# A change to a kernel

A Trainium2 kernel in raw Bass. Each change is traced through the code before it is run; then its result is given, and at the end why.

## The inputs

From the reference program:

~~~python
D_MODEL = 2048
BATCH = 1
SEQ = 256
DEPTH = 2
D_MIX = D_MODEL
HEAD_DIM = 128
N_HEADS_A = 8
N_HEADS_B = 8
D_A = N_HEADS_A * HEAD_DIM
D_B = N_HEADS_B * HEAD_DIM
IDX_HEADS = 16
IDX_DIM = 64
TOPK_MAX = 256
Q_BLOCK = 128
RET_CHUNK = 128
N_BUCKETS = 32
MAX_EXACT = 16
MAX_DISTANCE = 128
ROPE_BASE = 10000.0
EPS = 1e-6
IN_SIZES = (D_A, HEAD_DIM, HEAD_DIM, D_A, IDX_HEADS * IDX_DIM, IDX_DIM, IDX_HEADS, D_B, D_B, D_B, D_B)
N_IN = 2 * D_A + 2 * HEAD_DIM + IDX_HEADS * IDX_DIM + IDX_DIM + IDX_HEADS + 4 * D_B
DEPTH_2 = 1
PLE_DIM = 256
D_CONV = D_MODEL // 2
CONV_K = 3
D_REC = D_MODEL // 2
HG_HEAD_DIM = 128
HG_HEADS = D_REC // HG_HEAD_DIM
HG_VDIM = D_REC // HG_HEADS
CHUNK = 64
LB_FLOOR = 1e-30
IN_SPLITS = [D_CONV, D_CONV, D_CONV, D_CONV,
             D_REC, D_REC, D_REC, D_REC,
             D_MODEL, D_MODEL]
IN_COLS = sum(IN_SPLITS)
_drawn_inputs = setup_inputs
def setup_inputs(seed=0):
    out = dict(first_inputs(seed))
    for name, value in second_inputs(seed + 1).items():
        if name != "x":
            out[name + "_2"] = value
    return out
def setup_inputs(seed=0):
    import zlib
    import numpy as np
    out = dict(_drawn_inputs(seed))
    spreads = {}
    factors = {'q_norm_gain': 8.0,
     'k_norm_gain': 8.0,
     'ret_norm_gain': 4.968,
     'norm_mix_g_2': 4.236,
     'hg_norm_g_2': 64.0,
     'ple_norm_g_2': 64.0,
     'final_norm_g_2': 7.743,
     'p_2': 8.0,
     'w_ple_gate_2': 8.0,
     'w_ple_proj_2': 8.0}
    for name, (base, spread) in spreads.items():
        noise = np.random.default_rng([zlib.crc32(name.encode()), seed]).standard_normal(out[name].shape)
        drawn = base * np.exp(spread * noise) if base else spread * noise
        out[name] = __import__('jax').numpy.asarray(drawn.astype(out[name].dtype))
    for name, factor in factors.items():
        out[name] = (out[name] * factor).astype(out[name].dtype)
    return out
~~~

## The kernel

This version passes the check below. Parts that the changes do not touch are left out, as marked.

~~~python
from contextlib import ExitStack, contextmanager
import math
import numpy as np
import concourse.bass as bass
from concourse import mybir
F32 = mybir.dt.float32
F32R = mybir.dt.float32r
BF16 = mybir.dt.bfloat16
I32 = mybir.dt.int32
U8 = mybir.dt.uint8
ALU = mybir.AluOpType
ACT = mybir.ActivationFunctionType
AX = mybir.AxisListType.X
ds = bass.ds
P = 128
D = 2048
S = 256
M = S // P
KT = D // P
DEPTH = 2
HD = 128
NH = 8
# ... lines 23 to 45 left out
C_ID = 0
C_MASK = C_ID + P
# ... lines 48 to 56 left out
V1 = {"b_mod": (0, 96), "norm_gain": (96, 32)}
# ... lines 58 to 64 left out
KPG = P // NB
# ... lines 66 to 102 left out
class Seen:
    def __init__(self, eng, sem, start=0):
        self.eng, self.sem, self.n, self.i, self.per, self.base = eng, sem, start, None, 0, 0
    def next(self, more=1):
        self.n += more
        return self.n + self.base if self.i is None else self.i * self.per + (self.base + self.n)
    def skip(self, n):
        self.n += n
    def ahead(self, n):
        v = self.next(n)
        self.n -= n
        return v
@contextmanager
def loop(eng, turns, per):
    with eng.Fori(0, turns) as i:
        for s, n in per.items():
            s.i, s.per, s.base, s.n = i, n, s.n, 0
        yield i
        for s, n in per.items():
# ... lines 122 to 125 left out
def build(nc, x, c, positions, rel_bias, norm_gain, w_mod, b_mod, w_in, q_norm_gain, k_norm_gain, ret_norm_gain,
# ... lines 127 to 129 left out
    with ctx:
# ... lines 131 to 144 left out
        vcol = sb("vcol", [P, P + NV2])
        modc = sb("modc", [P, DEPTH * 48])
# ... lines 147 to 156 left out
        ident = kst[:, C_ID:C_ID + P]
        maskt = kst[:, C_MASK:C_MASK + 2 * P]
        eps = kst[:, C_EPS:C_EPS + 1]
        ones = kst[:, C_MASK + P:C_MASK + P + 1]
# ... lines 161 to 184 left out
        def v1(n, i=0, k=1):
            return vcol[:, V1[n][0] + i:V1[n][0] + i + k]
        def v2(n, i=0, k=1):
            return vcol[:, P + V2[n][0] + i:P + V2[n][0] + i + k]
# ... lines 189 to 216 left out
        def level_views(dst, src, levels_of=range(LEVELS)):
            for n in levels_of:
                h = 64 >> n
                dv, sv = (a.rearrange("p (n two t) -> p n two t", two=2, t=h) for a in (dst[:, n, :], src))
                yield (n, (dv[:, :, 0, :], sv[:, :, 0, :]), (dv[:, :, 1, :], sv[:, :, 1, :]),
                       sv[:, :, 0, h - 1:h].broadcast_to([P, S // (2 * h), h]))
        def of_layer(l):
            return lambda k: (one(acol, l * KT + k), one(modc, l * 48 + k))
# ... lines 225 to 229 left out
        tps = ctx.enter_context(nc.psum_tensor("tps", [P, 2, CH], F32))
        sps = ctx.enter_context(nc.psum_tensor("sps", [P, 2, CH], F32))
# ... lines 232 to 258 left out
        mod_summed = sem("mod_summed")
        mod_ready = sem("mod_ready")
        mod_taken = sem("mod_taken")
# ... lines 262 to 363 left out
        p_hi = sem("p_hi")
        p_lo = sem("p_lo")
# ... lines 366 to 394 left out
            return (wb2 if j < 2 else wa2)[:, 4 * (j % 2):4 * (j % 2) + 4, ds(col, n)]
        REC, GATES = 4096, 8192
        W2_PARTS = [(REC, 2), (REC + 1024, 4), (REC + 3072, 2), (GATES, 8)]
        CG, BG, XA, ZA = 0, 1024, 2048, 3072
        CONV_PAIRS = [(CG, BG), (XA, ZA), (CG + CH, XA + CH), (BG + CH, ZA + CH)]
        def slots_of_chunks():
            plan, item, piece = [{}, {}], 0, 8 * 4
            for l in range(DEPTH):
                for k in range(0 if l else FRONT, NCH + 5):
                    rows, mods = [], {}
                    for j in range(4):
                        rows.append(item % RAW)
                        item += 1
                        if 2 * j + 1 in PIECES[l].get(k, ()):
                            mods[2 * j + 1] = piece // 8, piece % 8, item % RAW
                            item, piece = item + 1, piece + 1
                    plan[l][k] = rows, mods
# ... lines 412 to 433 stand in the diff
        @block.sync
        def _(sp):
            free = Seen(sp, raw_read)
            def mod_pair(i, j):
                slot = (10 * i + j) % RAW
                sp.wait_ge(raw_read, free.next(2))
                for b in range(2):
                    sp.dma_start(raw[:, slot, :, :].rearrange("p (k a) n -> p k a n", a=2)[:, :, b, :],
                                 wm[0][:, 2 * j:2 * j + 2, b * D + i * CH:b * D + (i + 1) * CH])\
                      .then_inc(raw_landed[slot], 16)
            def vector_rows(name, ap, done):
                o, k = V2[name]
                sp.dma_start(xn[o:o + k, 0, 0, :], ap.rearrange("l (k p) -> (l k) p", p=P)).then_inc(done, 16)
            sp.dma_start(kst[:, :], consts).then_inc(s_const, 16)
            vector_rows("c", c, s_c)
            for j in range(2):
                mod_pair(0, j)
            sp.dma_start(xres[:, :, :], x_rows).then_inc(s_x, 16)
            sp.dma_start(vcol[0:96, 0:P], b_mod.rearrange("l (k p) -> (l k) p", p=P)).then_inc(s_vec, 16)
            sp.dma_start(vcol[96:128, 0:P], norm_gain.rearrange("l (k p) -> (l k) p", p=P)).then_inc(s_vec, 16)
# ... lines 454 to 461 left out
            def pieces(src, col, n, width=CH, kts=4):
                for j in range(RAW):
                    sp.wait_ge(raw_read, free.next(2))
                    sp.dma_start(raw[:, j, 0:kts, 0:width], src(j, col, width)).then_inc(raw_landed[j], 16)
            def land_pair(slot, src):
                sp.wait_ge(raw_read, free.next(2))
                sp.dma_start(raw[:, slot, :, :].rearrange("p (k a) n -> p k (a n)", a=2), src).then_inc(raw_landed[slot], 16)
            def land(slot, src, width=CH):
                sp.wait_ge(raw_read, free.next(2))
                sp.dma_start(raw[:, slot, :, 0:width], src).then_inc(raw_landed[slot], 16)
# ... lines 472 to 509 left out
        def _(pe):
            pe.sem_inc(split_used, SPL)
            pe.sem_inc(turned, 2)
            pe.sem_inc(mod_summed, 2)
# ... lines 514 to 519 left out
            def layer_pair(p):
# ... lines 521 to 524 left out
                for e in range(2):
                    for m in range(M):
                        o, col = e * S + m * P, (2 * p + e) * P
                        tr = pe.transpose(tps[:, p % 2, o:o + P], xl[:, m, col:col + P], ident)
                    tr.then_inc(turned, 1)
            def layer_ready(x):
                if x < 6:
                    layer_pair(x + 2)
                if x < 8:
                    t_lo.skip(2)
                    pe.wait_ge(turn_lo, t_lo.ahead(2))
            def gemm(turns, halves, group, width=CH, side=None, side_per=None, at=None,
# ... lines 537 to 539 left out
                def last_by_rows(n):
                    buf = (n // group + base) % 2
                    for m in range(M):
                        for x, (slot, kts) in enumerate(halves[n:]):
                            if m == 0:
                                pe.wait_ge(raw_read, lo.next(reads))
                            for u, kt in enumerate(kts):
# ... lines 547 to 550 left out
                                mm = pe.matmul(o, lo_m, w_hi[:, slot, u, 0:width], start=False,
                                               stop=x == 3 and u == len(kts) - 1)
                            if m == 1:
                                mm.then_inc(split_used, 1)
                        if m == 0:
                            mm.then_inc(first_rows, 1)
                def body(t, first):
                    for x, (slot, kts) in enumerate(halves):
# ... lines 559 to 561 left out
                            continue
                        buf = (x // group + base) % 2
                        if ready and first:
                            ready(x)
                        if x % group == 0:
                            pe.wait_ge(acc_taken, taken.next())
                        pe.wait_ge(raw_read, lo.next(reads))
                        for u, kt in enumerate(kts):
                            for m in range(M):
                                hi_m, lo_m = (a[:, kt, m * P:(m + 1) * P] for a in (ht_hi, ht_lo))
                                start, stop = x % group == 0 and u == 0, x % group == group - 1 and u == len(kts) - 1
                                o = acc[:, buf, m, 0:width]
                                pe.matmul(o, hi_m, w_hi[:, slot, u, 0:width], start=start, stop=False)
                                pe.matmul(o, hi_m, w_lo[:, slot, u, 0:width], start=False, stop=False)
                                mm = pe.matmul(o, lo_m, w_hi[:, slot, u, 0:width], start=False, stop=stop)
                        mm.then_inc(split_used, 1)
                        if at:
                            l, k = at[0], at[1] + x // 8
# ... lines 580 to 591 stand in the diff
                if turns == 1:
                    body(0, True)
                elif side:
                    body(0, True)
                    with loop(pe, turns - 1, {**per, **(side_per or {})}) as i:
                        body(i + 1, False)
                else:
                    with loop(pe, turns, per) as i:
                        body(i, False)
            def chunk_halves(n):
                return [(h % SPL, (2 * h, 2 * h + 1)) for h in range(8)] * n
            early = [0]
            def early_pair(p, source, wait):
                if p == 0:
                    early[0] = t_lo.n
                wait(p)
                for e in range(2):
                    pe.wait_ge(turn_lo, t_lo.ahead(0))
                    for m in range(M):
                        o = e * S + m * P
                        tr = pe.transpose(tps[:, p % 2, o:o + P], source(2 * p + e, m), ident)
                tr.then_inc(turned, 2)
                t_lo.skip(2)
            def early_side(at, source, wait):
                def side(t, x, first):
                    if at < x <= at + 6:
                        early_pair(x - at - 1, source, wait)
                return side
            def late_side(source, wait):
                def side(t, x, first):
                    if x == 3 or x == 4:
                        early_pair(x + 3, source, wait)
                return side
            def early_ready(x):
                if x < 8:
                    pe.wait_ge(turn_lo, early[0] + 2 * x + 4)
            def x_columns(k, m):
                return xres[:, m, k * P:(k + 1) * P]
            pe.wait_ge(s_const, 16)
            pe.wait_ge(s_c, 16)
# ... lines 632 to 646 stand in the diff
                w, g0 = (S, 2 * n) if n < 16 else (P, 4 * (n - 16))
                b_t = bucket_b[:, 0:S] if n < 16 else bucket_b[:, S:S + P]
                for e in range(CH // w):
                    at = P * (g0 + e)
                    mm = pe.matmul(key_cols[:, e * w:(e + 1) * w], key_pick[:, at:at + P], b_t, start=True, stop=True)
                mm.then_inc(keys_spread, 1)
            def look_up(n):
                if n % 4 == 0 and n:
                    pe.wait_ge(bias_ready, n // 4)
                pe.wait_ge(onehot_ready, n + 1)
                w = S if n < 16 else P
                for e in range(CH // w):
                    for m in range(w // P):
                        c = (n % 4 * (CH // w) + e) * KPG * NH + m * S
                        mm = pe.matmul(bias_cols[:, c:c + KPG * NH], onehot[:, n % 2, e * w + m * P:e * w + (m + 1) * P],
                                       rb_diag, start=True, stop=True)
                mm.then_inc(onehot_used, 1)
# ... lines 664 to 676 left out
            def pair_sums():
                pe.wait_ge(mod_taken, m_taken.next())
                m_taken.skip(1)
                pe.wait_ge(mod_ready, m_ready.next())
                for b in range(2):
                    for j in range(4):
                        mm = pe.matmul(tps[:, 1, 4 * b + j:4 * b + j + 1], macc[:, b, 0, j * P:(j + 1) * P], ones,
                                       start=True, stop=True)
                mm.then_inc(mod_summed, 2)
            def turn_rows(k):
# ... lines 687 to 689 left out
                for e in range(2):
                    for m in range(M):
                        o = e * S + m * P
                        tr = pe.transpose(tps[:, 0, o:o + P], xs[:, m, (k + e) * P:(k + e + 1) * P], ident)
                tr.then_inc(xt_turned, 1)
            def quarter_half(i, g, h):
                if g == 0:
                    t_lo.skip(2)
                    pe.wait_ge(turn_lo, t_lo.ahead(2))
                pe.wait_ge(raw_read, lo.next())
                slot = 2 * g + h
                for u in range(2):
                    kt = 4 * i + 2 * h + u
                    for m in range(M):
# ... lines 704 to 707 left out
                        mm = pe.matmul(o, lo_m, w_hi[:, slot, u, :], start=False, stop=kt == KT - 1)
                mm.then_inc(split_used, 1)
# ... lines 710 to 713 left out
            pe.transpose(tps[:, 0, 0:P], vcol[:, 0:P], ident)
            pe.transpose(tps[:, 0, P:P + NV2], xn[0:NV2, 0, 0, :], ident[0:NV2, 0:NV2]).then_inc(vec_turned, 1)
# ... lines 716 to 738 left out
            def index_queries(g):
                for b in range(2):
                    for m in range(M):
                        o = QI + (2 * g + b) * P
                        tr = pe.transpose(tps[:, 0, b * S + m * P:b * S + (m + 1) * P], proj[:, m, o:o + P], ident)
                tr.then_inc(qi_turned, 1)
            def index_dots(b):
                for e in range(2):
                    pe.wait_ge(dots_used, dots.next())
                    r = slice(64 * e, 64 * e + 64)
                    pe.matmul(sps[:, e, 0:P], qt[r, b, 0:P], kit[r, 0:P], start=True, stop=True)
                    pe.matmul(sps[:, e, P:P + S], qt[r, b, P:S], kit[r, :], start=True,
                              stop=True).then_inc(dots_ready, 1)
            def index_start(t, x, first):
                if x == 12:
                    pe.wait_ge(acc_taken, taken.ahead(1))
                    pe.wait_ge(k_ready, kr.next())
                    for m in range(M):
                        tr = pe.transpose(tps[:, 0, m * P:(m + 1) * P], xn[:, 0, m, :], ident)
                    tr.then_inc(k_turned, 1)
                if x == 14:
                    pe.wait_ge(kt_ready, ktt.next())
                    index_queries(0)
            def index(t, x, first):
                if x % 2 == 0:
                    k = x // 2
                    if k % 2 == 0:
                        pe.wait_ge(qit_ready, qit.next())
                    index_dots(k % 2)
                    if k % 2 and k < 7:
# ... lines 769 to 774 stand in the diff
                    gate_columns(l)
                if x == 10:
                    if l == 0:
                        pe.wait_ge(gate_rows, gt.next())
                    pe.wait_ge(k_ready, kr.next())
                    for m in range(M):
                        tr = pe.transpose(tps[:, 0, S + m * P:S + (m + 1) * P], xn[:, 1, m, :], ident)
                    tr.then_inc(k_turned, 1)
            def heads(t, x, first):
                if first and x == 0:
                    pe.wait_ge(kt_ready, ktt.next())
                    pe.wait_ge(mod_taken, m_taken.ahead(1))
                if x % 8 == 5:
                    pe.wait_ge(mod_taken, m_taken.ahead(1))
                if t == 2 and x == 3:
                    gate_columns(1)
                if t == 2 and x == 5:
                    pe.wait_ge(gate_rows, gt.next())
                for b in range(2):
                    if x % 8 == 0:
                        pe.wait_ge(qn_ready, qn.next())
                        for m in range(M):
                            tr = pe.transpose(tps[:, b, m * P:(m + 1) * P], xn[:, b, m, :], ident)
                        tr.then_inc(qn_turned, 1)
# ... lines 799 to 804 left out
                    if x % 8 == 5:
                        pe.wait_ge(probs_ready, prb.next())
                        for n in range(3):
                            tr = pe.transpose(tps[:, b, n * P:(n + 1) * P], lg[:, b, n * P:(n + 1) * P], ident)
                        tr.then_inc(probs_turned, 1)
# ... lines 810 to 816 left out
            def retention(l, u):
# ... lines 818 to 828 left out
                if u < 16 and n == 0:
                    pe.wait_ge(mod_taken, m_taken.ahead(1))
                for b in range(2):
                    h = 2 * p + b
                    if u < 16 and n == 0:
                        pe.wait_ge(rot_done, rd.next())
                        for w, col in enumerate((QB, KB)):
                            for m in range(M):
                                tr = pe.transpose(tps[:, b, w * S + m * P:w * S + (m + 1) * P],
                                                  proj[:, m, col + h * HD:col + (h + 1) * HD], ident)
                        tr.then_inc(rqk_turned, 1)
                    if u < 16 and n == 2:
                        if p == 0:
                            pe.wait_ge(y_ready, yr.ahead(2))
# ... lines 843 to 847 left out
            def gated_outputs(l):
                def wait(p):
                    if p == 0:
                        pe.wait_ge(y_ready, yr.ahead(2))
# ... lines 852 to 863 left out
            def embedding_turned(t, x, first):
                if x == 11:
                    pe.wait_ge(p_landed, 16)
                    for k in range(2):
                        for m in range(M):
                            o = k * S + m * P
                            tr = pe.transpose(tps[:, 0, o:o + P], p_in[:, m, k * P:(k + 1) * P], ident)
                    tr.then_inc(p_turned, 1)
            def next_layer(t, x, first):
                if x == 2:
                    pe.wait_ge(mod_taken, m_taken.ahead(1))
                    layer_pair(0)
                    layer_pair(1)
            for l in range(DEPTH):
                if l:
                    pe.wait_ge(mod_taken, m_taken.ahead(1))
# ... lines 880 to 887 left out
                if l == 0:
# ... lines 889 to 891 left out
                    pe.wait_ge(p_lo, 1)
# ... lines 893 to 901 left out
            def hgrn_scores(w):
# ... lines 903 to 918 left out
                for lv in range(3):
                    h = 64 >> lv
                    for m, c0 in enumerate(at):
                        for s0 in range(0, P, 2 * h):
                            for s in range(s0, s0 + h, 32):
                                n, t = min(h, 32), slice(s0 + h, s0 + 2 * h)
                                mm = pe.matmul(region[m][0][s:s + n, t], wk[:, lv, c0 + s:c0 + s + n],
                                               wk[:, lv, c0 + t.start:c0 + t.stop], start=True, stop=True)
                mm.then_inc(hg_a, 1)
# ... lines 928 to 934 left out
            def hgrn(t, x, first):
                g, n, c = 2 * t + x // 8, x % 8, x // 8
                begin = first and x < 8
                if n == 1:
                    pe.wait_ge(hg_in, hin.next())
                    for b in range(2):
                        for m in range(M):
                            tr = pe.transpose(tps[:, 0, b * S + m * P:b * S + (m + 1) * P], xn[:, b, m, :], ident)
                    tr.then_inc(hg_turned, 1)
# ... lines 944 to 954 left out
            def conv_turn(b, u=True, gate=True):
                pe.wait_ge(cv_in, cin.next())
                pe.wait_ge(cv_y, cy.next())
                for m in range(M):
                    if u:
                        tr = pe.transpose(tps[:, b, m * P:(m + 1) * P], xn[:, b, m, :], ident)
                    if gate:
                        tr = pe.transpose(tps[:, b, S + m * P:S + (m + 1) * P], lgc[:, b, m, :], ident)
                tr.then_inc(cv_turned, 1)
# ... lines 964 to 966 left out
            def conv_second(t, x, first):
                if x in (2, 3, 5, 6):
                    conv_turn((2, 3, 5, 6).index(x) % 2, gate=False)
                if 10 <= x < 14:
                    if x == 10:
                        pe.wait_ge(hg_y, 1 + NH)
                    for b in range(2):
                        col = 3072 + (2 * (x - 10) + b) * P
                        pe.wait_ge(cv_y, cy.ahead(1 + b))
                        pe.wait_ge(turn_lo, t_lo.next())
                        for m in range(M):
                            tr = pe.transpose(tps[:, b, m * P:(m + 1) * P], proj[:, m, col:col + P], ident)
                        tr.then_inc(turned, 1)
            def outputs_ready(x):
                if x < 4:
                    pe.wait_ge(turn_lo, t_lo.ahead(2) - 6 + 2 * x)
                else:
                    pe.wait_ge(ya_lo, 2 * x - 6)
            def last_gates(t, x, first):
                if first and (x == 1 or x == 3):
                    pe.wait_ge(turn_lo, t_lo.ahead(2))
                    for b in range(2):
                        conv_turn(b, u=False)
            for col, n in W2_PARTS:
# ... lines 991 to 993 left out
                elif col == REC:
# ... lines 995 to 1014 left out
        def _(act):
# ... lines 1016 to 1029 left out
            def link(ins):
                ins.then_inc(act_link, 1)
                act.wait_ge(act_link, linked.next())
            linked = Seen(act, act_link)
            def split(turns, nh, group, width=CH, halves=2, evac=None, side=None, side_per=None, at=None,
# ... lines 1035 to 1075 left out
                elif flush:
# ... lines 1077 to 1144 left out
            def steps(n, count):
                for j in range(n, n + count):
# ... lines 1147 to 1152 left out
                    act.activation(o, o, ACT.Relu, bias=ones, scale=-1.0).then_inc(onehot_ready, 1)
# ... lines 1154 to 1180 left out
            act.activation(vcol[:, 0:P], tps[:, 0, 0:P], ACT.Copy)
            act.activation(vcol[:, P + KT:P + NV2], tps[:, 0, P + KT:P + NV2], ACT.Copy).then_inc(vec_ready, 1)
# ... lines 1183 to 1215 left out
            def embedding_tiles(t, x, first):
                if x == 15:
                    act.wait_ge(p_turned, 1)
                    act.activation(pt_hi, tps[:, 0, :].rearrange("p (k t) -> p k t", t=S), ACT.Copy).then_inc(p_hi, 1)
# ... lines 1220 to 1251 left out
            for l in range(DEPTH):
# ... lines 1253 to 1282 left out
                def squares(a, z):
                    act.wait_ge(acc_taken, first_acc + (6 if a else 7))
                    for m in range(M):
# ... lines 1286 to 1288 left out
                        link(r)
# ... lines 1290 to 1531 left out
            at = slice(3 * CH, 4 * CH)
# ... lines 1533 to 1546 left out
        def _(dve):
            dve.sem_inc(raw_read, 8)
            dve.sem_inc(mod_taken, 1)
# ... lines 1550 to 1556 left out
            def link(ins):
                ins.then_inc(dve_link, 1)
                dve.wait_ge(dve_link, linked.next())
# ... lines 1560 to 1563 left out
            def split(turns, nh, group, width=CH, halves=2, evac=None, side=None, side_per=None, at=None,
# ... lines 1565 to 1571 left out
                def body(t, first):
                    for x in range(nh):
                        j = x // halves % RAW
                        if at:
                            here = at[0], at[1] + x // 8, x % 8
                            rows, mods = PLAN[here[0]][here[1]]
                            j = rows[x % 8 // 2]
                        pair = turning.get(x) if turning and first else None
                        if pair in (1, 5, 7):
                            layer_scaled(pair, scales)
                        dve.wait_ge(hi_ready, hi.next())
                        dve.tensor_tensor(w_lo[:, x % SPL, :, 0:width],
                                          raw[:, j, 2 * (x % halves):2 * (x % halves) + 2, 0:width],
                                          w_hi[:, x % SPL, :, 0:width].bitcast(F32), ALU.subtract)\
                           .then_inc(raw_read, 2 // halves)
                        own.skip(2 // halves)
                        if pair is not None:
                            if pair == 3:
                                layer_scaled(pair, scales)
                            layer_low(pair)
# ... lines 1592 to 1598 stand in the diff
                        if evac and x % group == min(3, group - 1) and not (first and x < group):
                            g = x // group - 1
                            take(t * gb + g, (g + base) % 2)
                        if first and prior and x == prior_at:
                            last, n, size = prior
                            dve.wait_ge(split_used, results.next(size))
                            last(n, 1 - base)
                        if side:
                            side(t, x, first)
                body(0, True)
                if turns > 1:
                    per = {hi: nh, results: nh if evac else 0, **(side_per or {})}
                    if evac in owners:
                        per.update(owners[evac])
                    per.update({s: 16 * nh // (RAW * halves) for s in m_land})
                    per[own] = nh
                    with loop(dve, turns - 1, per) as i:
                        body(i + 1, False)
                if not evac:
                    results.skip(turns * nh)
                elif flush:
# ... lines 1620 to 1626 left out
            def layer_scaled(p, scales):
                if p % 2:
# ... lines 1629 to 1631 left out
                    for e in range(2):
                        scale, bias = scales(2 * p + e)
                        r = dve.tensor_scalar(h32[:, p % 2, e, :], tps[:, p % 2, e * S:(e + 1) * S], scale, bias,
                                              ALU.mult, ALU.add)
# ... lines 1636 to 1641 left out
            def early_pair(p, gain=None):
                dve.wait_ge(turn_hi, t_hi.next(2))
                for e in range(2):
                    k = 2 * p + e
                    src, h, o = tps[:, p % 2, e * S:(e + 1) * S], ht_hi[:, k, :].bitcast(F32), ht_lo[:, k, :]
                    if gain and gain(k) is not None:
                        r = dve.scalar_tensor_tensor(o, src, gain(k), h, ALU.mult, ALU.subtract)
                    else:
                        r = dve.tensor_tensor(o, src, h, ALU.subtract)
# ... lines 1651 to 1662 left out
            link(dve.tensor_copy(pcol, pcol_i))
            for m in range(M):
                o, q = (slice(0, S), slice(0, S)) if m == 0 else (slice(S, 384), slice(P, S))
# ... lines 1666 to 1669 left out
            def buckets():
                dve.wait_ge(clip_ready, 1)
                dve.wait_ge(sign_used, NB - EXACT - 1)
                dve.scalar_tensor_tensor(bucket_b, sps[:, 1, 0:384], 0.5, bucket, ALU.mult, ALU.add).then_inc(buckets_ready, 1)
# ... lines 1674 to 1677 left out
            dve.wait_ge(vec_ready, 1)
            m_free, m_sum = Seen(dve, mod_summed), Seen(dve, mod_summed, 2)
            m_land = [Seen(dve, s) for s in raw_landed]
            own = Seen(dve, raw_read, 8)
            def mod_piece(n, q, slot):
                to = home(n)
                if q == 0:
                    dve.wait_ge(mod_summed, max(2 + 8, 2 * n))
                dve.wait_ge(raw_landed[slot], m_land[slot].next(16))
                for u in range(2):
                    src, c_col = raw[:, slot, 2 * u:2 * u + 2, :], v2("c", 2 * q + u)
                    if q == 0 and u == 0:
                        r = dve.tensor_scalar(to, src, c_col, None, ALU.mult)
                    else:
                        dve.wait_ge(raw_read, own.ahead(0))
                        r = dve.scalar_tensor_tensor(to, src, c_col, to, ALU.mult, ALU.add)
                    r.then_inc(raw_read, 1)
                    own.skip(1)
# ... lines 1696 to 1705 stand in the diff
                dve.wait_ge(squares_ready, sqr.next(8))
                dve.tensor_reduce(st[:, 0:2], st[:, 56:64].rearrange("p (m g) -> p m g", m=M), AX, ALU.add)\
                   .then_inc(row_summed, 1)
            def row_inverse():
                dve.wait_ge(root_ready, root.next())
                dve.reciprocal(st[:, 22:24], st[:, 2:4]).then_inc(rstd_ready, 1)
            def row_scale():
                row_sum()
                row_inverse()
            def row_steps(x):
                if x == 9:
                    row_sum()
                if x == 10:
                    row_inverse()
            def angles():
                for m in range(M):
                    r = dve.tensor_scalar(ang[:, m, :], kst[:, C_INV:C_INV + HD // 2], pcol[:, m:m + 1], None, ALU.mult)
                link(r)
                big = 1.5 * 2 ** 23
                link(dve.tensor_scalar(ang_n, ang, 1.0 / (2 * math.pi), big, ALU.mult, ALU.add))
                link(dve.tensor_scalar(ang_n, ang_n, -big, None, ALU.add))
# ... lines 1727 to 1730 left out
                for cc in (c1, c2, c3):
                    link(dve.scalar_tensor_tensor(ang, ang_n, -cc, ang, ALU.mult, ALU.add))
                link(dve.tensor_scalar(ang, ang, 3.1415925, -3.1415925, ALU.min, ALU.max))
                link(dve.tensor_scalar(ang_n, ang, -1.0, None, ALU.mult))
                dve.tensor_tensor(ang_n, ang, ang_n, ALU.min).then_inc(rot_ready, 1)
            def lower_bound():
                dve.wait_ge(lb_exp, 1)
                link(dve.reciprocal(lb_t[:, 0, :], lb_t[:, 1, :]))
                link(dve.tensor_tensor(lb_t[:, 0, :], lb_t[:, 0, :], lb_t[:, 1, :], ALU.mult))
                link(dve.tensor_tensor(lb_t[:, 1, :], lb_t[:, 0, :], lb_t[:, 0, :], ALU.subtract))
                link(dve.tensor_scalar(lb_t[:, 1, :], lb_t[:, 1, :], 0.0, 1.0 - 1e-6, ALU.max, ALU.min))
                dve.tensor_scalar(lbc[:, 0:NH], lb_t[:, 1, :], -1.0, 1.0, ALU.mult, ALU.add)
                link(dve.tensor_scalar(lbc[:, NH:2 * NH], lb_t[:, 1, :], 1e-30, None, ALU.max))
            modc_pairs, b_pairs = (a[:, o:o + 2 * KT].rearrange("p (a k) -> p a k", a=2) for a, o in
                                   ((modc, 0), (vcol, V1["b_mod"][0])))
            def columns(i):
                at = slice(4 * i, 4 * i + 4)
                dve.wait_ge(mod_summed, m_sum.next(2))
                dve.tensor_tensor(modc_pairs[:, :, at], tps[:, 1, 0:8].rearrange("p (a k) -> p a k", a=2), b_pairs[:, :, at],
                                  ALU.add).then_inc(mod_taken, 2)
                dve.wait_ge(mod_taken, 1 + 2 * (i + 1))
                dve.scalar_tensor_tensor(acol[:, at], modc[:, KT + 4 * i:KT + 4 * i + 4], 1.0,
                                         v1("norm_gain", 4 * i, 4), ALU.add, ALU.mult).then_inc(columns_ready, 1)
            def modulate(i, j, u):
# ... lines 1755 to 1757 left out
                kt, src, to = 2 * j + u, raw[:, slot, 2 * u:2 * u + 2, :], macc[:, :, u, :]
                if j == 0:
                    r = dve.tensor_scalar(to, src, v2("c", kt), None, ALU.mult)
                else:
                    dve.wait_ge(raw_read, own.ahead(-1))
                    r = dve.scalar_tensor_tensor(to, src, v2("c", kt), to, ALU.mult, ALU.add)
# ... lines 1764 to 1770 left out
            dve.wait_ge(mod_summed, m_free.next(2))
            for u in range(2):
                modulate(0, 0, u)
            for i in range(4):
# ... lines 1775 to 1785 left out
                dve.wait_ge(raw_read, own.ahead(0))
                dve.tensor_tensor(macc[:, :, 0, :], macc[:, :, 0, :], macc[:, :, 1, :], ALU.add).then_inc(mod_ready, 1)
# ... lines 1788 to 1797 left out
                for e in range(2):
                    if i < 3:
                        if e == 0:
                            dve.wait_ge(mod_summed, m_free.next(2))
                        modulate(i + 1, 0, e)
                    tiles_low(4 * i + 2 * e)
            results.skip(16)
            groups[0] += 2
            rl, sc, lbr, prb, ho = (Seen(dve, s) for s in (relu_ready, scores_ready, lb_ready, probs_ready, heads_out))
            du, rsr, rtk, rrt = Seen(dve, dots_used, 1), Seen(dve, rs_ready), Seen(dve, ret_taken, 2), Seen(dve, ret_root)
            gar, mbr = Seen(dve, ga_ready), Seen(dve, idx_causal)
            mbd = Seen(dve, mb_ready)
            mtk = Seen(dve, mod_taken, 1)
            mtk.skip(8)
            def gains_of_layer(l):
                dve.wait_ge(mod_taken, mtk.next(12))
                dve.scalar_tensor_tensor(acol[:, l * KT:(l + 1) * KT], modc[:, l * 48 + KT:l * 48 + 2 * KT], 1.0,
                                         v1("norm_gain", l * KT, KT), ALU.add, ALU.mult).then_inc(scale_ready, 1)
# ... lines 1816 to 1822 stand in the diff
                    dve.wait_ge(rstd_ready, 4)
                dve.tensor_scalar(xl[:, 1, c * CH:(c + 1) * CH], xres[:, 1, c * CH:(c + 1) * CH], st[:, 23:24], None,
                                  ALU.mult).then_inc(rows_scaled[1], 1)
            def layer_rows(t, x, first):
                if first and x < 2:
                    rows_by_scale(2 + x)
            for l in range(DEPTH):
                if l:
                    split(1, 4, 1, halves=1, side=gains_of_second, prior=(last_rows, 3, 8), prior_at=2)
                    row_scale()
                    rows_by_scale(0)
                    rows_by_scale(1)
                def index_sum(k):
                    for e in range(2):
                        dve.wait_ge(relu_ready, rl.next())
                        dve.wait_ge(dots_used, du.next())
                        for m in range(M):
                            o = slice(0, P) if m == 0 else slice(P, 384)
                            w = WI + 2 * k + e
                            r = dve.scalar_tensor_tensor(idx[:, o], sps[:, e, o], proj[:, m, w:w + 1], idx[:, o],
                                                         ALU.mult, ALU.add)
# ... lines 1844 to 1854 left out
                def norms_and_selection(t, x, first):
                    if x == 0 or x == 2:
                        index_sum(6 + x // 2)
                    if x == 2:
                        dve.wait_ge(dots_used, du.ahead(1))
# ... lines 1860 to 1865 left out
                    if 5 <= x < 5 + TOPK // 8:
                        for m in range(M):
                            r = dve.max(tmp8[:, m, :], tiles[m])
                        link(r)
                        for m in range(M):
                            r = dve.match_replace(tiles[m], tmp8[:, m, :], tiles[m], -3.4e38)
                        link(r)
# ... lines 1873 to 1878 left out
                def outputs(col):
                    for b in range(2):
                        dve.wait_ge(probs_ready, prb.next())
                        link(dve.reciprocal(st[:, 52 + 2 * b:54 + 2 * b], st[:, 48 + 2 * b:50 + 2 * b]))
# ... lines 1883 to 1888 left out
                def heads(t, x, first):
                    if x % 8 == 3 and not (first and x < 8):
                        outputs(t * (-4 * HD) + (GA + (4 if x > 8 else 10) * HD))
                    if x % 8 == 6:
                        for b in range(2):
                            dve.wait_ge(scores_ready, sc.next())
                            dve.wait_ge(lb_ready, lbr.next())
                            link(dve.scalar_tensor_tensor(lg[:, b, :], sps[:, b, 0:384], SCALE, lb_s[:, b, :],
                                                          ALU.mult, ALU.add))
                            dve.tensor_reduce(st[:, 44 + 2 * b:45 + 2 * b], lg[:, b, 0:P], AX, ALU.max, negate=True)\
                               .then_inc(logits_ready, 1)
                            dve.tensor_reduce(st[:, 45 + 2 * b:46 + 2 * b], lg[:, b, P:384], AX, ALU.max, negate=True)\
                               .then_inc(max_ready, 1)
                def retention(u):
# ... lines 1903 to 1914 left out
                    if u % 4 == 0 and 8 <= u <= 20:
# ... lines 1916 to 1919 left out
                        link(r)
# ... lines 1921 to 1924 left out
                    if u % 4 == 2 and 10 <= u <= 22:
                        dve.wait_ge(ret_root, rrt.next())
                        link(dve.reciprocal(st[:, 4:8], st[:, 0:4]))
# ... lines 1928 to 1939 left out
                link(dve.memset(idx, 0.0))
# ... lines 1941 to 1948 left out
                def rotate(h):
# ... lines 1950 to 1956 left out
                    link(dve.tensor_tensor(t4[3], x2, cos, ALU.mult))
                    dve.tensor_tensor(x1, t4[0], t4[1], ALU.subtract)
                    dve.tensor_tensor(x2, t4[2], t4[3], ALU.add).then_inc(rot_done, 1)
# ... lines 1960 to 1976 left out
                def gated_rows(g, b, l=l):
# ... lines 1978 to 1980 left out
                    dve.tensor_tensor(t, t, proj[:, 1, g % 2 * 1024:(g % 2 + 1) * 1024].rearrange("p (m n) -> p m n", m=M),
                                      ALU.add).then_inc(x_ready, 1)
                def outputs_turned(t, x, first):
                    early_tiles(x, None, True, of_outputs(l))
                def last_rows(g, b):
                    gated(g, b)
                    at = slice(g * CH, (g + 1) * CH)
                    dve.wait_ge(acc_taken, 2 + LAYER - 4)
                    for m, done in enumerate((x_half, x_ready)):
                        y = proj[:, 1, 1024 + m * CH:1024 + (m + 1) * CH]
                        dve.tensor_tensor(xres[:, m, at], xres[:, m, at], y, ALU.add).then_inc(done, 1)
                def embedding_tiles(t, x, first):
                    if x == 15:
                        dve.wait_ge(p_hi, 1)
                        dve.tensor_tensor(pt_lo, tps[:, 0, :].rearrange("p (k t) -> p k t", t=S), pt_hi.bitcast(F32),
                                          ALU.subtract).then_inc(p_lo, 1)
# ... lines 1997 to 2013 left out
            def hgrn_merge():
                dve.wait_ge(hg_a, har.next())
                for r in range(5):
                    dve.sem_inc(dve_passed, 1)
                    src = (sps[:, r // 2, r % 2 * S:(r % 2 + 1) * S] if r < 4 else tps[:, 1, 0:S])\
                        .rearrange("p (m t) -> p m t", m=M)
                    o = dve.copy_predicated(hat, lvm[:, r, :].unsqueeze(1).broadcast_to([P, M, P]), src)
                    if r < 4:
                        link(o)
# ... lines 2023 to 2038 left out
            def hgrn(t, x, first):
# ... lines 2040 to 2048 left out
                if n == 5:
# ... lines 2050 to 2052 left out
                    link(dve.tensor_scalar(hb, hs[:, 0:S], one_lb, floor, ALU.mult, ALU.add))
                    dve.tensor_scalar(hs[:, 0:S], hb, 2.0 ** -60, None, ALU.max)
                    dve.tensor_scalar(hs[:, S:2 * S], hb, 2.0 ** -60, 2.0 ** 60, ALU.min, ALU.mult).then_inc(hg_f, 1)
                if n == 6:
                    dve.wait_ge(hg_ln, hln.next())
                    link(dve.tensor_tensor(hs[:, 0:S], hs[:, 0:S], hs[:, S:2 * S], ALU.add))
                    for m in range(M):
                        r = dve.tensor_tensor_scan(bsc[:, m, :], ones128, lfs[:, m, :], 0.0, ALU.mult, ALU.add)
# ... lines 2061 to 2076 left out
            for col, n in W2_PARTS:
                accs.skip(n)
                if col == GATES:
                    dve.wait_ge(s_levels, 16)
                    link(dve.memset(hat, 0.0))
# ... lines 2082 to 2088 left out
            def conv_taps(k, gate):
                b = k % 2
                dve.wait_ge(cv_u, cuu.next())
                link(dve.tensor_scalar(ct[:, b, :], ut[:, b, 2:258], one(cw, 16 + k), None, ALU.mult))
                link(dve.scalar_tensor_tensor(ct[:, b, :], ut[:, b, 1:257], one(cw, 8 + k), ct[:, b, :], ALU.mult, ALU.add))
                if gate:
                    link(dve.scalar_tensor_tensor(ct[:, b, :], ut[:, b, 0:256], one(cw, k), ct[:, b, :], ALU.mult, ALU.add))
                    r = dve.tensor_tensor(yp[:, k, :], ct[:, b, :], tps[:, b, S:2 * S], ALU.mult)
                else:
                    r = dve.scalar_tensor_tensor(yp[:, k, :], ut[:, b, 0:256], one(cw, k), ct[:, b, :], ALU.mult, ALU.add)
# ... lines 2099 to 2146 left out
            def add_x(g, b):
                xs = xres[:, :, ds(g * CH, CH)]
                dve.tensor_tensor(xs, acc[:, b, :, :], xs, ALU.add).then_inc(acc_taken, 1)
# ... lines 2150 to 2154 left out
            def weighted(g):
                dve.wait_ge(acc_taken, accs.next())
                e, xs = (a[:, :, g * CH:(g + 1) * CH] for a in (emb_in, xres))
                link(dve.tensor_tensor(e, e, proj[:, :, g * CH:(g + 1) * CH], ALU.mult))
                dve.tensor_tensor(xs, xs, e, ALU.add).then_inc(x_ready, 1)
# ... lines 2160 to 2170 left out
            at = slice(3 * CH, 4 * CH)
            dve.wait_ge(fin_g, 16)
            for m in range(M):
                dve.wait_ge(gate_ready, m + 1)
                link(dve.tensor_tensor(emb_in[:, m, at], emb_in[:, m, at], proj[:, m, at], ALU.mult))
                dve.tensor_tensor(xres[:, m, at], xres[:, m, at], emb_in[:, m, at], ALU.add).then_inc(x_half, 1)
                dve.wait_ge(end_squares, 9 + m)
                dve.tensor_reduce(st[:, m:m + 1], end_sums[:, m, :], AX, ALU.add).then_inc(end_summed, 1)
# ... lines 2179 to 2185 left out
        def _(pool):
            pool.sem_inc(x_ready, 2)
            pool.wait_ge(s_const, 16)
            pool.tensor_copy(key_pick.rearrange("p (k b) -> p k b", b=NB), bc(ident, NB)).then_inc(pick_ready, 1)
            linked = Seen(pool, pool_link)
            def link(ins):
                ins.then_inc(pool_link, 1)
                pool.wait_ge(pool_link, linked.next())
# ... lines 2194 to 2212 left out
            for l in range(DEPTH):
# ... lines 2214 to 2217 left out
                pool.wait_ge(turned, xfree.ahead(2))
# ... lines 2219 to 2234 left out
                if l == 0:
                    pool.wait_ge(mod_taken, 1 + 12)
                    pool.wait_ge(bias_ready, 6)
                with loop(pool, 2, {qnf: 4, lbf: 4}) as i:
                    for n in range(4):
# ... lines 2240 to 2244 left out
                        pool.tensor_tensor(lb_s[:, b, :], bias[:, ds(h, 1), :].rearrange("p a k -> p (a k)"), mb,
                                           ALU.add).then_inc(lb_ready, 1)
# ... lines 2247 to 2261 left out
            def hgrn_scale():
                pool.wait_ge(hg_ss, hss.next(2))
                link(pool.tensor_tensor(st[:, 2:4], st[:, 0:2], eps.broadcast_to([P, M]), ALU.add))
# ... lines 2265 to 2287 left out
            def conv_inputs(k, u=True, gate=True):
                b, at = k % 2, slice(k * P, (k + 1) * P)
# ... lines 2290 to 2306 left out
            def mix(col):
                return lambda o, k: pool.tensor_tensor(o, proj[:, :, ds(4096 + col + k * P, P)],
                                                       proj[:, :, ds(6144 + col + k * P, P)], ALU.add)
# ... lines 2310 to 2316 left out
            for g in range(3):
                pool.wait_ge(x_ready, 2 + 8 + g + 1)
                at = slice(g * CH, (g + 1) * CH)
# ... lines 2320 to 2325 left out
_INS = ["x", "c", "positions", "rel_bias", "norm_gain", "w_mod", "b_mod", "w_in", "q_norm_gain", "k_norm_gain",
# ... lines 2327 to 2341 left out
~~~

## The check

Each version is built for the chip and then run in the instruction-level simulator with its race detector on. The run must end, and the outputs must be finite and agree with the reference within bounds. A version can fail by a data race, a semaphore race, a deadlock, NaN or inf, wrong values, a read of memory that it has not written, or a refusal by the build. The simulator fills memory that was never written with NaN and refuses most reads of bytes that still belong to an earlier tile.

## Change 1, to the kernel above

~~~diff
--- before.py
+++ after.py
@@ -412,22 +412,21 @@
                 assert item % RAW == 0 and piece % 8 == 0
             return plan
         PLAN = slots_of_chunks()
-        SUM_AT, TAKE_AT = {}, {}
+        SUMS, TAKES = {}, {}
         for l in range(DEPTH):
             for k in range(0 if l else FRONT, NCH + 5):
                 for x, (n, q, slot) in PLAN[l][k][1].items():
                     if q == 7:
-                        SUM_AT[n], TAKE_AT[n] = (l, k, 7), (l, k + 1, 3)
                         if 8 <= k < 11:
                             at = k if x == 1 else k + 1
-                            SUM_AT[n], TAKE_AT[n] = (l, at, 1), (l, at, 5)
-                        if k == 11:
-                            SUM_AT[n], TAKE_AT[n] = (l, k + 1, 2), (l, k + 1, 6)
-                        if k == 13:
-                            SUM_AT[n], TAKE_AT[n] = (l, k + 2, 7), (l, k + 3, 3)
-                        if k == 18:
-                            SUM_AT[n], TAKE_AT[n] = (l, k, 5), None
-        SUMS, TAKES = ({v: n for n, v in d.items() if v} for d in (SUM_AT, TAKE_AT))
+                            SUMS[l, at, 1], TAKES[l, at, 5] = (n, (0, 1)), (n, (0, 1))
+                        elif k == 11 or k == 12:
+                            SUMS[l, 12, 2], TAKES[l, 12, 6] = (n, (0, 1)), (n, (0, 1))
+                        elif k == 18:
+                            SUMS[l, k, 6] = n, (0, 1)
+                        else:
+                            SUMS[l, k, 7], TAKES[l, k + 1, 3] = (n, (0,)), (n, (0,))
+                            SUMS[l, k + 1, 2], TAKES[l, k + 1, 6] = (n, (1,)), (n, (1,))
         def home(n):
             return (macc_h if n in (6, 7, 11) else macc)[:, n % 2, :, :]
         block = ctx.enter_context(nc.Block())
@@ -580,12 +579,14 @@
                             if x % 8 in PLAN[l][k][1]:
                                 lo.skip(2)
                             if (l, k, x % 8) in SUMS:
-                                n = SUMS[l, k, x % 8]
+                                n, parts = SUMS[l, k, x % 8]
                                 if 8 <= k < 12:
                                     pe.wait_ge(qt_ready, qtr.ahead(2))
                                 if k == 12:
                                     pe.wait_ge(rqt_ready, rq.ahead(2))
-                                mod_sums(home(n))
+                                if k == 18:
+                                    pe.wait_ge(p_lo, 1)
+                                mod_columns(home(n), parts)
                         if side:
                             side(t, x, first)
                 per = {taken: len(halves) // group, lo: len(halves)}
@@ -632,15 +633,16 @@
             pe.transpose(tps[:, 0, P:P + KT], xn[0:KT, 0, 0, :], ident[0:KT, 0:KT]).then_inc(vec_turned, 1)
             m_taken = Seen(pe, mod_taken)
             m_ready = Seen(pe, mod_ready)
-            def mod_sums(src):
+            def mod_columns(src, parts):
                 pe.wait_ge(mod_taken, m_taken.next())
-                m_taken.skip(1)
-                pe.wait_ge(mod_ready, m_ready.next())
-                for e in range(2):
+                m_taken.skip(len(parts) - 1)
+                if 0 in parts:
+                    pe.wait_ge(mod_ready, m_ready.next())
+                for e in parts:
+                    b = e if len(parts) == 2 else 1
                     for j in range(4):
-                        mm = pe.matmul(tps[:, 1, 4 * e + j:4 * e + j + 1], src[:, e, j * P:(j + 1) * P], ones,
-                                       start=True, stop=True)
-                mm.then_inc(mod_summed, 2)
+                        tr = pe.transpose(tps[:, b, j * P:(j + 1) * P], src[:, e, j * P:(j + 1) * P], ident)
+                tr.then_inc(mod_summed, len(parts))
             def spread_keys(n):
                 if n >= 1:
                     pe.wait_ge(spread_read, n)
@@ -769,6 +771,7 @@
                         index_queries(k // 2 + 1)
             def gate_columns(l):
                 pe.wait_ge(mod_taken, 1 + 12 * (l + 1))
+                pe.wait_ge(mod_taken, m_taken.ahead(1))
                 pe.transpose(tps[0:KT, 0, 0:P], modc[:, l * 48 + 32:l * 48 + 48], ident).then_inc(gate_turned, 1)
             def gate_and_keys(l, x):
                 if x == 9 and l == 0:
@@ -1592,7 +1595,7 @@
                         if x % halves == 0:
                             m_land[j].skip(16)
                         if at and here in TAKES:
-                            mod_take(TAKES[here])
+                            mod_take(*TAKES[here])
                         if at and x % 8 in mods:
                             n, q, slot = mods[x % 8]
                             mod_piece(n, q, slot)
@@ -1696,10 +1699,13 @@
                 if q == 7:
                     dve.wait_ge(raw_read, own.ahead(0))
                     dve.sem_inc(mod_ready, 1)
-            def mod_take(n):
-                dve.wait_ge(mod_summed, m_sum.next(2))
-                dve.tensor_tensor(modc[:, 8 * n:8 * n + 8], tps[:, 1, 0:8], vcol[:, V1["b_mod"][0] + 8 * n:V1["b_mod"][0] + 8 * n + 8],
-                                  ALU.add).then_inc(mod_taken, 2)
+            def mod_take(n, parts):
+                dve.wait_ge(mod_summed, m_sum.next(len(parts)))
+                at = slice(8 * n + 4 * parts[0], 8 * n + 4 * (parts[-1] + 1))
+                src = tps[:, :, :] if len(parts) == 2 else tps[:, 1:2, :]
+                link(dve.tensor_reduce(modc[:, at], src.rearrange("p b (j q) -> p (b j) q", q=P), AX, ALU.add))
+                dve.tensor_tensor(modc[:, at], modc[:, at], v1("b_mod", at.start, at.stop - at.start), ALU.add)\
+                   .then_inc(mod_taken, len(parts))
             root, accs = Seen(dve, root_ready), Seen(dve, acc_taken, 2)
             sqr = Seen(dve, squares_ready)
             def row_sum():
@@ -1816,7 +1822,7 @@
                 dve.wait_ge(scale_ready, l)
             def gains_of_second(t, x, first):
                 if x == 1:
-                    mod_take(9)
+                    mod_take(9, (0, 1))
                     gains_of_layer(1)
             def rows_by_scale(c):
                 if c == 0:
~~~

### Trace

**Step 1. Diff, in order.**
- Plan: `SUM_AT/TAKE_AT` become `SUMS/TAKES` holding `(n, parts)`. Cases k = 8..10, 11/12 and 18 use both parts. All other k split into part 0 at (k,7)/(k+1,3) and part 1 at (k+1,2)/(k+1,6). The k == 13 delay goes.
- PE gemm hook: unpacks parts, adds a `p_lo` wait at k == 18, calls `mod_columns`.
- `mod_sums` becomes `mod_columns`: transposes into tps bank 0 and/or 1, with `mod_summed` += len(parts).
- `gate_columns`: extra `mod_taken` wait.
- DVE hook and `mod_take`: a reduce of tps into modc, then the b_mod add, with `mod_taken` += len(parts).
- `gains_of_second`: `mod_take(9, (0, 1))`.

**Step 2. Arithmetic.** The old matmul gave `sum_q src[q, e, j*P + r]` in row r. The new transpose puts `src[q, e, j*P + r]` at row r, column j*P + q, and the reduce over q gives the same number. With two parts, `tps[:, :, :]` becomes [128, 8, 128] and fills modc columns 8n..8n+7. With part 1 alone, bank 1 gives 4 columns at 8n+4..8n+7. `v1("b_mod", at.start, 4 or 8)` starts at vcol 0 + at.start, as before. The shapes agree.

**Step 3. Operand legality.** Each transpose is [128,128] F32 from SBUF with `ident` F32, and four fill 512 fp32, exactly one 2 KiB bank. The reduce has one PSUM input and an SBUF output. The add has two SBUF inputs over all partitions, so both start in the same quadrant. The Trainium skill's PSUM page says VectorE may take at most one tensor input from PSUM, and that holds. No transpose accumulates, so written bits cause no addition.

**Step 4. Same-engine hazard in `mod_take`.** The add reads what the reduce wrote. `link(...)` increments `dve_link` and waits on it. `at` selects a static PLAN row, so a runtime turn could not choose it correctly; in a body with turns = 1 the extra links are counted in Python. Calls outside the printed lines are not visible.

**Step 5. Semaphore counts.** `mod_taken` starts at 1. PE's `m_taken` is at 2n before piece n. Two parts: wait 2n+1, skip(1), count 2n+2. Split: part 0 waits 2n+1, and part 1 waits 2n+2, reached when part 0's take adds 1. Part 1's take brings 2n+3, which the next piece wants. For n = 4 these are 9, 10, 11. `mod_summed` starts at 2, and DVE's waits are 2n+3 and 2n+4, or 2n+4 at once. PE orders part 1 behind DVE's part 0 take, so no increment is ambiguous. `mod_piece` waits for `max(2 + 8, 2 * n)`; from n = 5 on that is 2n, meaning all sums through n-2, still including both parts.

**Step 6. Does part 1 stall the pipeline?** PE at (k+1,2) has already issued half 2 with its `split_used` increment, then waits for DVE's take at (k+1,3). DVE needs w_hi for half 3. If SPL is 4 (its line is left out), that slot was released by the previous chunk's half 7. DVE's accumulator take at x = 3 belongs to the finished chunk. The following take at half 6 needs the slot of half 2, already released. This pattern closes under that depth.

**Step 7. k = 7 into heads.** PE at (8,0) waits `m_taken.ahead(1)`, meaning part 0 taken at DVE (8,3), then writes q transposes to both banks. At (8,2) the hook waits `qt_ready` before part 1 overwrites bank 1. At x = 5 PE waits `m_taken.ahead(1)`, met by DVE (8,6), before the probs transposes. DVE does that take before its side waits on scores. Ordered.

**Step 8. k = 8..10.** Both banks are written at x = 1 after `qt_ready`, taken at x = 5, and PE waits `mod_taken` before the probs transposes at x = 5. Bank 0 is now covered by the same two waits.

**Step 9. k = 11/12.** Sum at (12,2) after `rqt_ready`; take at (12,6). The next retention transposes wait `mod_taken`. If two pieces ended at 11 and 12, one dictionary key would lose a piece. PIECES is left out, so this is not established. The former code treated only 11 specially.

**Step 10. Bank 0 users.** Index and key transposes use bank 0 while split sums use only bank 1. `gate_columns` writes bank 0 and now waits `m_taken.ahead(1)`. Its older wait for 1 + 12(l+1) needs both parts of n = 5 when l = 0. If that piece ended one chunk earlier, with the gate at x = 9 of a two-chunk gemm, part 1 at x = 10 would come too late. An earlier end leaves no problem. PIECES and the call lines are hidden, so this stays an open risk.

**Step 11. k = 18.** `embedding_turned` fills tps bank 0 at x = 11. ACT reads it, then DVE reads it and increments `p_lo`. The sum at (18,6) now waits `p_lo` ≥ 1 before overwriting bank 0. DVE produces that at half 15, whose slot PE has released by half 11 at depth 4. The take is `mod_take(9, (0, 1))` in the next layer, and PE's `next_layer` waits `mod_taken` before `layer_pair`. Closed.

**Step 12. k = 13.** Formerly moved to (15,7)/(16,3); now it would be (13,7)/(14,3) and (14,2)/(14,6) in bank 1. `early_pair` writes both banks, and its printed body waits only `turn_lo` and `wait(p)`. If a piece ends at 13 and early pairs run in chunk 14, bank 1 could collide. Whether a piece ends there, where `early_side` is placed, and the rest of `wait(p)` are all in left-out lines. Retention's own transposes stop at u < 16 and wait `mod_taken`.

**Step 13. Source lifetime.** Part 1 reads macc or macc_h up to three halves later. Reuse as a modulation buffer is guarded by `mod_summed`. Other users of macc_h are not printed.

**Step 14. Weighing.** Every printed access is counted and ordered, and the widened bank 0 use received matching waits. The riskiest new access is the bank 0 transpose at (18,6), closed by `pe.wait_ge(p_lo, 1)`. The main remaining doubts are the k = 13 placement (race or deadlock) and the gate at l = 0 (deadlock), both resting on unprinted lines. The forecast is a pass, with moderate confidence.

Verdict before the run: it passes the check (chance of passing: 62 in 100).

### Result

The version passed the check. It also gave the right result on a Trainium2 chip.

## Why change 1 passed

A near version failed with a data race:

~~~text
PsumBankConflict: PSUM bank conflict (core 0): PE WRITE(tps) and the earlier DVE READ(tps) both use PSUM bank 4, partitions 0-31, and nothing orders them: the earlier instruction is DVE instruction #629 and engine PE is only synchronized with DVE instructions through #627.
Prior Instruction I-13971 : DVE TensorTensor wait:S[p_hi]>=1 out=[dt.float32r@ht_lo_set+1024:[[4096, 128], [1, 512]]] in=[dt.float32@tps_set:[[1024, 128], [1, 512]], dt.float32@ht_hi_set+1024:[[4096, 128], [1, 512]]] op=AluOpType.subtract  update:S[p_lo]++1
[cut]
~~~

From that version to this one:

~~~diff
--- before.py
+++ after.py
@@ -586,5 +586,5 @@
                                     pe.wait_ge(rqt_ready, rq.ahead(2))
                                 if k == 18:
-                                    pe.wait_ge(p_hi, 1)
+                                    pe.wait_ge(p_lo, 1)
                                 mod_columns(home(n), parts)
                         if side:
~~~

The weakest point is k == 18. The old sum was made at half 5 and wrote only a few columns of `tps[:, 1]`. The new one, at half 6, has both parts, so `tr = pe.transpose(tps[:, b, j * P:(j + 1) * P], ...)` also fills bank 0 of `tps`. There `embedding_turned` has put the embedding transposes for two readers. ACT copies them to `pt_hi` and increments `p_hi`. DVE then waits for `p_hi`, reads the same `tps[:, 0, :]` for the subtraction into `pt_lo`, and increments `p_lo`.

`pe.wait_ge(p_lo, 1)` puts the write after the last reader. ACT's read is covered too, since DVE itself waited for `p_hi`.

The near version waited for `p_hi`. Its message names DVE #629, a subtract waiting `S[p_hi]>=1` and updating `S[p_lo]++1`, against a PE write to `tps` in PSUM bank 4, with PE synchronized with DVE only through #627. The deciding rule is in the message and in the Trainium skill's PSUM page: two engines on one bank and quadrant need an order. The wait does not hang: PE has already issued half 14, so the split slot that DVE's half 15 needs is released.

The trace in hindsight. The forecast was right, and step 11 decided it: bank 0 is read by ACT and then DVE, and `p_lo` follows both. The counts of step 5 recount correctly: for n = 4, PE waits 9 and 10, and the takes end at 11.

Step 14's "Every printed access is counted and ordered" is false: step 12 had left the printed bank 1 writes of `early_pair` without a shown order against a split sum after k = 13.

Steps 10, 12 and 13 rested on left-out lines, as did the lost dictionary key in step 9; step 6 assumed an SPL of 4. The passing run settles that none of these fails in this schedule, though not which hidden line closes each.

To carry over. When a PSUM result is widened into a bank that another step uses, list every engine that reads that bank and, where each reader itself waited for the one before, wait on the semaphore of the last reader; an earlier reader's semaphore in the chain does not cover it.
